# A change to a kernel

A Trainium2 kernel in raw Bass. Each change is traced through the code before it is run; then its result is given, and at the end why.

## The inputs

From the reference program:

~~~python
D_MODEL = 1024
BATCH = 1
SEQ = 256
DEPTH = 2
HEAD_DIM = 64
POOL_WINDOWS = (2, 4, 8, 16)
POOL_GROUPS = 4
POOL_GROUP_DIM = 64
POOL_WIDTH = POOL_GROUPS * POOL_GROUP_DIM
DIFF_HEADS = 4
DIFF_V_DIM = 2 * HEAD_DIM
DIFF_QK_WIDTH = DIFF_HEADS * 2 * HEAD_DIM
DIFF_WIDTH = DIFF_HEADS * DIFF_V_DIM
SB_HEADS = 4
SB_WIDTH = SB_HEADS * HEAD_DIM
FOX_HEADS = 4
FOX_WIDTH = FOX_HEADS * HEAD_DIM
N_BRANCHES = 4
BRANCH_WIDTHS = (POOL_WIDTH, DIFF_WIDTH, SB_WIDTH, FOX_WIDTH)
MIX_WIDTH = POOL_WIDTH + DIFF_WIDTH + SB_WIDTH + FOX_WIDTH
IN_SPLITS = (POOL_WIDTH,
             DIFF_QK_WIDTH, DIFF_QK_WIDTH, DIFF_WIDTH,
             SB_WIDTH, SB_WIDTH, SB_WIDTH,
             FOX_WIDTH, FOX_WIDTH, FOX_WIDTH, FOX_HEADS,
             N_BRANCHES * D_MODEL)
D_IN = sum(IN_SPLITS)
D_FF = -(-(8 * D_MODEL) // (3 * 256)) * 256
Q_BLOCK = 128
ROPE_THETA = 10000.0
NORM_EPS = 1e-6
kernel_name = 'hybrid_gated_parallel_mixers'
_drawn_inputs = setup_inputs
def setup_inputs(seed: int = 0) -> dict:
    key = jax.random.key(seed)
    ks = jax.random.split(key, 22)
    branch_row_scale = jnp.concatenate(
        [jnp.full((w,), w ** -0.5, jnp.float32) for w in BRANCH_WIDTHS])[:, None]
    return {
        'x': _normal(ks[0], (BATCH, SEQ, D_MODEL), 1.0),
        'attn_norm': 1.0 + _normal(ks[1], (DEPTH, D_MODEL), 0.02),
        'ffn_norm': 1.0 + _normal(ks[2], (DEPTH, D_MODEL), 0.02),
        'w_in': _normal(ks[3], (DEPTH, D_MODEL, D_IN), D_MODEL ** -0.5),
        'b_gate': _normal(ks[4], (DEPTH, N_BRANCHES, D_MODEL), 0.1),
        'b_forget': 3.0 + _normal(ks[5], (DEPTH, FOX_HEADS), 0.5),
        'pool_w': _normal(ks[6], (DEPTH, POOL_GROUPS, POOL_GROUP_DIM, POOL_GROUP_DIM), POOL_GROUP_DIM ** -0.5),
        'pool_scale': 1.0 + _normal(ks[7], (DEPTH, POOL_WIDTH), 0.02),
        'diff_q_norm': 1.0 + _normal(ks[8], (DEPTH, HEAD_DIM), 0.02),
        'diff_k_norm': 1.0 + _normal(ks[9], (DEPTH, HEAD_DIM), 0.02),
        'diff_subln': 1.0 + _normal(ks[10], (DEPTH, DIFF_V_DIM), 0.02),
        'lam_q1': _normal(ks[11], (DEPTH, HEAD_DIM), 0.1),
        'lam_k1': _normal(ks[12], (DEPTH, HEAD_DIM), 0.1),
        'lam_q2': _normal(ks[13], (DEPTH, HEAD_DIM), 0.1),
        'lam_k2': _normal(ks[14], (DEPTH, HEAD_DIM), 0.1),
        'fox_q_norm': 1.0 + _normal(ks[15], (DEPTH, HEAD_DIM), 0.02),
        'fox_k_norm': 1.0 + _normal(ks[16], (DEPTH, HEAD_DIM), 0.02),
        'w_branch': _normal(ks[17], (DEPTH, MIX_WIDTH, D_MODEL), 1.0) * branch_row_scale,
        'w_out': _normal(ks[18], (DEPTH, D_MODEL, D_MODEL), D_MODEL ** -0.5),
        'w_ffn_up': _normal(ks[19], (DEPTH, D_MODEL, 2 * D_FF), D_MODEL ** -0.5),
        'w_ffn_down': _normal(ks[20], (DEPTH, D_FF, D_MODEL), D_FF ** -0.5),
    }
def setup_inputs(seed=0):
    import zlib
    import numpy as np
    out = dict(_drawn_inputs(seed))
    spreads = {}
    factors = {'ffn_norm': 3.148,
     'pool_scale': 4.962,
     'diff_q_norm': 5.343,
     'diff_k_norm': 5.142,
     'diff_subln': 5.259,
     'lam_q1': 2.732,
     'lam_q2': 2.81,
     'lam_k2': 2.675,
     'fox_q_norm': 8.0,
     'fox_k_norm': 8.0}
    for name, (base, spread) in spreads.items():
        noise = np.random.default_rng([zlib.crc32(name.encode()), seed]).standard_normal(out[name].shape)
        drawn = base * np.exp(spread * noise) if base else spread * noise
        out[name] = __import__('jax').numpy.asarray(drawn.astype(out[name].dtype))
    for name, factor in factors.items():
        out[name] = (out[name] * factor).astype(out[name].dtype)
    return out
~~~

## The kernel

This version passes the check below. Parts that the changes do not touch are left out, as marked.

~~~python
import math
from contextlib import ExitStack
import numpy as np
import concourse.bass as bass
from concourse import mybir
F32 = mybir.dt.float32
F32R = mybir.dt.float32r
BF16 = mybir.dt.bfloat16
I32 = mybir.dt.int32
ALU = mybir.AluOpType
ACT = mybir.ActivationFunctionType
AX_X = mybir.AxisListType.X
P = 128
TT = 2
SEQ = TT * P
DEPTH = 2
D = 1024
KD = D // P
HD = 64
NC = 512
# ... lines 21 to 70 left out
U = len(UNITS)
# ... lines 72 to 88 left out
def timetable(*entries):
    table = {}
    for slot, stage, *args in entries:
# ... lines 92 to 102 stand in the diff
BIAS_AT = [G0 + 1 + 4 * g for g in range(8)]
PE_MID = {0: [("tr_norm", "attn", 1, 0), ("tr_norm", "attn", 1, 1)],
# ... lines 105 to 108 left out
def stage_parts(stage, *args):
    if stage == "tr_norm":
        which, t, b = args
        return [((stage, which, t, b), "ABTO"[2 * t + b])]
    if stage == "tr_qk":
        return [((stage, args[0], t), QK_BANKS[args[0]][t]) for t in range(TT)]
    if stage == "tr_ss":
# ... lines 116 to 122 stand in the diff
    if stage == "scores":
        kind, h = args
        return [((stage, kind, h), "AB")]
# ... lines 126 to 130 left out
STAGE_EVENTS = [e for e, _ in stage_parts(*PE_NEXT)]
# ... lines 132 to 134 left out
QUAD = 32
NQUAD = P // QUAD
FF_BLOCKS = [4] * NPAIR + [2]
FF_DONE = [FIRST[("ffu", _p)] + 4 for _p in range(NPAIR)] + [LAST["fflast"] + 1]
FF_TURN = [_u + 1 for _u in FF_DONE[:-1]] + [FF_DONE[-1] + 4]
TURN_AT = {"dq": 16, "fox": 33, "diff": 48}
# ... lines 141 to 147 stand in the diff
        SPREAD_AT.setdefault(_u, []).append((_s, _way))
for _s, _at in PROBS_AT.items():
    for _u, _way in zip(_at, ("probs_out", "probs_back")):
        SPREAD_AT.setdefault(_u, []).append((_s, _way))
for _p, _u in enumerate(FF_TURN):
    for _a in range(NQUAD):
# ... lines 154 to 175 stand in the diff
    (41, "maxima", "fox", 0), (41, "pv_evac", "diff", 2), (41, "softmax", "fox", 0), (41, "probs_turn", "fox", 0),
    (44, "gate", 3), (45, "pv_evac", "diff", 3), (46, "diff_norm"), (46, "turn", "diff"), (47, "maxima", "fox", 1),
    (48, "softmax", "fox", 1), (48, "probs_turn", "fox", 1), (49, "gate", 4), (49, "pool_evac_b"), (52, "gate", 5),
# ... lines 179 to 222 left out
def constant_blocks():
    q = np.arange(P)
    key, col = q[:, None], q[None, :]
    blocks = {}
    blocks["ident"] = np.eye(P)
# ... lines 228 to 234 stand in the diff
    ang = np.arange(SEQ, dtype=np.float32)[:, None] * inv[None, :]
    cos, sin = np.cos(ang), np.sin(ang)
    cc = np.concatenate([cos, cos], 1).reshape(TT, P, HD)
    ss = np.concatenate([-sin, sin], 1).reshape(TT, P, HD)
# ... lines 239 to 241 left out
    blocks["lam"] = np.tile(np.array(lam), (P, 1))
    blocks["one_minus_lam"] = np.tile(1.0 - np.array(lam), (P, 1))
# ... lines 244 to 250 left out
def build(nc, x, attn_norm, ffn_norm, w_in, b_gate, w_branch, w_out, w_ffn_up, w_ffn_down, consts, params, turned_x, out):
# ... lines 252 to 258 left out
    with ExitStack() as ctx:
        def sb(name, shape, dt=F32, stack=ctx, align=32):
            return stack.enter_context(nc.sbuf_tensor(name, shape, dt, align_bytes=align))
        event_order, more_in_first = {}, {}
        first_norm = {("norm", "attn", t, b): 4 * (b + 1) for t in range(TT) for b in range(2)}
        def signal(name, events, more=0):
            events = list(events)
            semaphore = ctx.enter_context(nc.semaphore(name))
            event_order[id(semaphore)] = {e: i + 1 for i, e in enumerate(events)}
            more_in_first[id(semaphore)] = more
            assert len(event_order[id(semaphore)]) == len(events)
            return semaphore
        def nth(semaphore, layer, event):
            order_in_layer = event_order[id(semaphore)]
            if layer == 0 and event in first_norm:
                return first_norm[event]
            return layer * len(order_in_layer) + order_in_layer[event] + more_in_first[id(semaphore)]
        def sem(name):
            return ctx.enter_context(nc.semaphore(name))
# ... lines 278 to 281 left out
        hT = [sb("hT_hi", [P, KD, SEQ], F32R, align=LINE), sb("hT_lo", [P, KD, SEQ], F32R, align=LINE)]
# ... lines 283 to 289 stand in the diff
        lamv = parameters[:, 4 * HD:8 * HD].rearrange("p (n d) -> p n d", n=4)
# ... lines 291 to 306 left out
        mixing = ExitStack()
        oT = [sb("oT_hi", [P, 10, SEQ], F32R, mixing, LINE), sb("oT_lo", [P, 10, SEQ], F32R, mixing, LINE)]
        queries = [sb(f"queries_{part}", [P, 4, SEQ], F32R, mixing, LINE) for part in ("hi", "lo")]
# ... lines 310 to 318 stand in the diff
        o_d = sb("o_d", [P, TT, 4, P], F32, mixing)
        v_s = sb("v_s", [P, TT, 256], F32, mixing)
# ... lines 321 to 325 left out
        forgetsT = {"fq": queries[0][:, 2, :], "fk": keys[0][:, 2, :]}
        sb1 = sb("sb1", [P, 2, 384], F32, mixing)
        sb2 = sb("sb2", [P, 2, 384], F32, mixing)
# ... lines 329 to 334 stand in the diff
        ffn_area = ExitStack()
        aT = [sb("aT_hi", [P, KF, SEQ], F32R, ffn_area, LINE), sb("aT_lo", [P, KF, SEQ], F32R, ffn_area, LINE)]
        ffn_area.close()
        def scratch(t, n, width=512):
            return wide[:, t, 2048 + n * 512:2048 + n * 512 + width]
        XN, TA, TB, SQ = range(4)
        def xn(which, t):
            at, width = {"dq": (2048, 512), "dk": (0, 512), "fq": (512, 256), "fk": (768, 256), "fox": (512, 512)}[which]
            return wide[:, t, at:at + width]
        pool_u = [v_s[:, t, :] for t in range(TT)]
        pooledT = foxes["fq"][:, :, :]
        first_gain = wide[:, 0, 0:KD]
        first_x = wide[:, 0, KD:KD + KD * SEQ].rearrange("p (k q) -> p k q", k=KD)
        def hn(t):
            return wide[:, t, 0:D]
        gain_row = {"ffn": wide[:, 0, D:2 * D], "attn": wide[:, 1, D:2 * D]}
# ... lines 351 to 358 left out
        normed_place = (quads(wide[:, 0, 0:D]), quads(wide[:, 1, 0:D]))
        unused = (quads(o_d[:, :, :, :].rearrange("p t h d -> p (t h d)")), quads(probs_room[:, 0:D]))
        def turning(stage):
# ... lines 362 to 370 stand in the diff
        def spread_columns(stage, t, blocks):
            return turning(stage)[1][:, :, t, blocks[0]:blocks[1], :].rearrange("p g k q -> p k g q")
        def by_quads(part, blocks, t):
# ... lines 374 to 378 left out
        def c(name):
            a, w = ccol[name]
            return con[:, a:a + w]
        bulk = ctx.enter_context(nc.psum_tensor("bulk", [P, 2, TT, NC], F32))
        bankAB = ctx.enter_context(nc.psum_tensor("bankAB", [P, 2, NC], F32))
        bankT = ctx.enter_context(nc.psum_tensor("bankT", [P, NC], F32))
        bankO = ctx.enter_context(nc.psum_tensor("bankO", [P, NC], F32))
        bank = {"A": bankAB[:, 0, :], "B": bankAB[:, 1, :], "T": bankT[:, :], "O": bankO[:, :]}
# ... lines 387 to 394 left out
        stage_done = signal("stage_done", STAGE_EVENTS, -2 * TT)
        lhs_hi = signal("lhs_hi", evac_events(ACT_ORDER), KD - 2 - 2 * TT)
        lhs_lo = signal("lhs_lo", evac_events(DVE_ORDER), KD - 2 * TT)
# ... lines 398 to 409 left out
        act_step, vec_step, pool_step = sem("act_step"), sem("vec_step"), sem("pool_step")
# ... lines 411 to 414 left out
        u_ready = signal("u_ready", range(TT))
        forget_in = signal("forget_in", range(TT))
# ... lines 417 to 419 left out
        turned = [(w, t) for w in ("dq", "dk") for t in range(TT)] + ["fq", "fk"]
        qkT_ready = signal("qkT_ready", turned)
        forgetsT_ready = signal("forgetsT_ready", ["both"])
        qkT_hi = signal("qkT_hi", turned)
# ... lines 424 to 433 stand in the diff
        maxed = signal("maxed", jobs)
        exped = signal("exped", jobs)
        probs_ready = signal("probs_ready", jobs)
# ... lines 437 to 457 left out
        block_turned = signal("block_turned", turned_stages)
# ... lines 459 to 470 stand in the diff
            else:
                engine.wait_ge(block_spread, 16 * NQUAD * NQUAD * nth(block_spread, layer, stage))
        def wait_probs(engine, layer, job):
            engine.wait_ge(probs_back, 16 * NQUAD * nth(probs_back, layer, job))
        def rows_to_dram(engine, layer, stage):
            if layer:
                wait_spread(engine, layer - 1, stage)
            engine.wait_ge(block_turned, nth(block_turned, layer, stage))
            engine.dma_start(dram_rows[stage].rearrange("a r b x -> (a r) b x"),
                             turning(stage)[0].rearrange("p b t k q -> p b (t k q)")).then_inc(rows_out, 16)
        def rows_from_dram(engine, layer, stage):
            engine.wait_ge(rows_out, 16 * nth(rows_out, layer, stage))
# ... lines 483 to 485 left out
        def probs_to_dram(engine, layer, job):
            if layer:
                wait_probs(engine, layer - 1, job)
            engine.wait_ge(probs_turned, nth(probs_turned, layer, job))
            engine.dma_start(dram_probs[job].rearrange("a r b x -> (a r) b x"),
                             probs_turning[job].rearrange("p (b x) -> p b x", b=NQUAD)).then_inc(probs_out, 16)
        def probs_from_dram(engine, layer, job):
            if job in (("diff", 2), ("diff", 3)):
                engine.wait_ge(probsT_ready, nth(probsT_ready, layer, job[1] - 2))
            if job == ("fox", 1):
                engine.wait_ge(stage_done, nth(stage_done, layer, ("pv", "diff", 3)))
            engine.wait_ge(probs_out, 16 * nth(probs_out, layer, job))
            for b in range(NQUAD):
                engine.dma_start(probs_spread[job][b * QUAD:(b + 1) * QUAD, :].rearrange("p (a x) -> p a x", a=NQUAD),
                                 dram_probs[job][:, :, b, :].rearrange("a r x -> r a x")).then_inc(probs_back, 16)
        def wait_item(engine, layer, name, t):
            if t == 0 and name in EARLY:
                engine.wait_ge(early_done, nth(early_done, layer, name))
            else:
                engine.wait_ge(unit_done, nth(unit_done, layer, LAST[name]))
# ... lines 506 to 515 left out
        def _(sp):
            filled = [0] * RAW
            def load_unit(g):
# ... lines 519 to 523 left out
                rows = weights[matrix][layer, k * P:(k + 2) * P, :].rearrange("(k p) n -> p k n", p=P)
# ... lines 525 to 539 left out
            tiles = w_in[0, 2 * P:4 * P, OFF["dq"]:OFF["dq"] + NC].rearrange("(k p) n -> k p n", p=P)
# ... lines 541 to 610 left out
            def count_step():
                steps[0] += 1
                return steps[0]
# ... lines 614 to 676 left out
        def _(act):
            steps = [0]
            def count_step():
                steps[0] += 1
                return steps[0]
# ... lines 682 to 735 left out
            def qk_evac(layer, which):
# ... lines 737 to 745 left out
            def pool_evac_a(layer):
                act.wait_ge(stage_done, nth(stage_done, layer, ("pool_a",)))
                act.activation(pooledT, bank["T"].rearrange("p (n q) -> p n q", n=2), ACT.Copy).then_inc(pooled, 1)
            def pool_evac_b(layer):
# ... lines 750 to 752 left out
            def ss(layer):
                act.wait_ge(y_ready["attn"], nth(y_ready["attn"], layer, "y"))
                for t in range(TT):
                    wait_item(act, layer, "ss", t)
                    src = item_bank(layer, ITEM_AT["ss"], t)
                    act.activation(scratch(t, SQ), src, ACT.Copy, scale=y_attn[:, t:t + 1]).then_inc(ss_staged, 1)
            def ss_evac(layer):
                for t in range(TT):
                    act.wait_ge(stage_done, nth(stage_done, layer, ("tr_ss", t)))
                    src = bank["TO"[t]].rearrange("p (k q) -> p k q", k=4)
# ... lines 763 to 768 stand in the diff
                        .then_inc(v_ready, 1)
            def pf(layer):
                for t in range(TT):
# ... lines 772 to 790 stand in the diff
            def svfq(layer):
                act.wait_ge(normed, nth(normed, layer, ("dk", 1)))
                fox_staged(layer, "fq", "svfq", 256, v_s)
            def fkfv(layer):
                fox_staged(layer, "fk", "fkfv", 0, v_f)
            def fox_evac(layer, which):
                wait_spread(act, layer, "fox")
                at = 2 * ("fq", "fk").index(which)
                for t in range(TT):
                    last = act.activation(by_quads(qT[which][0], (0, 2), t), spread_columns("fox", t, (at, at + 2)), ACT.Copy)
                last.then_inc(qkT_hi, 1)
            def forget_evac(layer):
# ... lines 803 to 805 left out
            def softmax(layer, kind, h):
# ... lines 807 to 809 left out
                for b, m in (("A", 0), ("B", 1)):
                    act.activation(expd[:, m, P:P + SEQ], bank[b][:, P:P + SEQ], ACT.Exp, bias=nmx[:, m:m + 1],
                                   accum_out=den[:, m:m + 1])
                    last = act.activation(expd[:, m, 0:P], bank[b][:, 0:P], ACT.Exp, bias=nmx[:, 2 + m:3 + m],
                                          accum_out=den[:, 2 + m:3 + m])
                last.then_inc(exped, 1)
            def probs_evac(layer, kind, h):
# ... lines 817 to 826 left out
            def diff_evac(layer, t):
                wait_spread(act, layer, "diff")
                lhs_part(layer, ("diff", t), by_quads(oT[0], (2, 6), t), spread_columns("diff", t, (0, 4)), gsub)
            def sigmoid(layer, n, t):
# ... lines 831 to 833 left out
            def merged_evac(layer, j):
# ... lines 835 to 838 left out
            def ff_gate(layer, p):
# ... lines 840 to 842 left out
                for t in range(TT):
# ... lines 844 to 846 left out
                    act.activation(ff_tmp(t, p, width), item_bank(layer, ITEM_AT[item], t)[:, 0:width],
                                   ACT.Sigmoid, scale=y_ffn[:, t:t + 1]).then_inc(ff_sig, 1)
            def act_evac(layer, p):
                wait_spread(act, layer, ("act", p))
                for t in range(TT):
                    lhs_part(layer, ("act", p, t), by_quads(aT[0], act_blocks(p), t), spread_columns(("act", p), t, (0, FF_BLOCKS[p])))
# ... lines 853 to 866 stand in the diff
            act.dma_start(raw[:, 0, 0, :], w_in[0, 0:P, OFF["dq"]:OFF["dq"] + NC]).then_inc(first_tile_loaded[0], 16)
            act.dma_start(raw[:, 0, 1, :], w_in[0, P:2 * P, OFF["dq"]:OFF["dq"] + NC]).then_inc(raw_loaded[0], 16)
            act.preload_act_table_set("natural_log_exp_and_others")
            for u in range(2):
# ... lines 871 to 874 left out
                act.activation(w_hi[:, u, 0, :], raw[:, u, 0, :], ACT.Copy).then_inc(first_tile_ready, 1)
                loaded[u] += 16
                act.wait_ge(raw_loaded[u], loaded[u])
                act.activation(w_hi[:, u, 1, :], raw[:, u, 1, :], ACT.Copy).then_inc(hi_ready, 1)
# ... lines 879 to 900 left out
        def _(vec):
            steps = [0]
            def count_step():
                steps[0] += 1
                return steps[0]
# ... lines 906 to 1016 left out
            def fox_forget(layer):
# ... lines 1018 to 1027 left out
            def cum_evac(layer):
                vec.wait_ge(stage_done, nth(stage_done, layer, ("cum",)))
# ... lines 1030 to 1032 left out
                vec.wait_ge(vec_step, count_step())
                vec.tensor_tensor(low.bitcast(F32R), cumulated, high, ALU.subtract).then_inc(vec_step, 1)
                vec.wait_ge(vec_step, count_step())
                vec.tensor_scalar(forgets["fk"][:, :, :, 2:4], forgets["fq"][:, :, :, 0:2], -1.0, None, ALU.mult) \
                    .then_inc(forget_out, 1)
            def pool_evac_b(layer):
                vec.wait_ge(lhs_hi, nth(lhs_hi, layer, ("pool", 1)))
# ... lines 1040 to 1053 stand in the diff
                    high, low = (by_quads(part, (0, 4), t) for part in qT[which])
                    if which in TURN_AT:
# ... lines 1056 to 1058 left out
                    vec.tensor_tensor(low, src, high.bitcast(F32), ALU.subtract).then_inc(qkT_ready, 1)
            def fox_evac(layer, which):
                vec.wait_ge(qkT_hi, nth(qkT_hi, layer, which))
                at = 2 * ("fq", "fk").index(which)
                for t in range(TT):
                    high, low = (by_quads(part, (0, 2), t) for part in qT[which])
                    last = vec.tensor_tensor(low, spread_columns("fox", t, (at, at + 2)), high.bitcast(F32), ALU.subtract)
                last.then_inc(qkT_ready, 1)
            def ss_evac(layer):
# ... lines 1068 to 1075 left out
            def sb_evac(layer, pair):
                lhs_rest(layer, ("sb", pair), oT[1][:, 6 + pair, :], bank["O"][:, 0:SEQ], oT[0][:, 6 + pair, :])
            def maxima(layer, kind, h):
# ... lines 1079 to 1105 left out
                        vec.tensor_scalar(probs_of["fox"][i][:, P:P + SEQ], expd[:, i, P:P + SEQ], r[:, i:i + 1], None, ALU.mult)
                        last = vec.tensor_scalar(probs_of["fox"][i][:, 0:P], expd[:, i, 0:P],
                                                 r[:, 2 + i:3 + i], None, ALU.mult)
# ... lines 1109 to 1112 left out
                    vec.tensor_copy(o_d[:, :, h, :], bank["O"][:, 0:SEQ].rearrange("p (t d) -> p t d", t=TT)) \
# ... lines 1114 to 1148 left out
                    vec.scalar_tensor_tensor(out=wide[:, t, g * NC:(g + 1) * NC], in0=item_bank(layer, ITEM_AT[("gate", g)], t),
                                             scalar=y_attn[:, t:t + 1], in1=bias[:, g % 2, :], op0=ALU.mult,
                                             op1=ALU.add).then_inc(gate_ready, 1)
# ... lines 1152 to 1177 left out
            def turn_blocks(layer, stage, ready, event, source):
                vec.wait_ge(ready, nth(ready, layer, event))
                turned, _, blocks = turning(stage)
                for t in range(TT):
                    last = vec.transpose(turned[:, :, t, 0:blocks, :].rearrange("p g k q -> p k g q"),
                                         source(t).rearrange("p (k g q) -> p k g q", g=NQUAD, q=QUAD))
                last.then_inc(block_turned, 1)
            def turn(layer, stage):
# ... lines 1186 to 1191 left out
            def probs_turn(layer, kind, h):
# ... lines 1193 to 1195 left out
                elif layer:
                    vec.wait_ge(probs_out, 16 * nth(probs_out, layer - 1, jobs[-1]))
                n = len(probs_of[kind])
                turned = probs_turning[kind, h].rearrange("p (g i k q) -> p i k g q", g=NQUAD, i=n, k=3)
                for i in range(n):
                    last = vec.transpose(turned[:, i, :, :, :], probs_of[kind][i].rearrange("p (k g q) -> p k g q", g=NQUAD, q=QUAD))
                last.then_inc(probs_turned, 1)
            def act_turn(layer, p):
                turn_blocks(layer, ("act", p), ff_ready, (p, 1), lambda t: ff_act(t, p, FF_BLOCKS[p] * P))
            def act_evac(layer, p):
                for t in range(TT):
                    lhs_rest(layer, ("act", p, t), by_quads(aT[1], act_blocks(p), t),
                             spread_columns(("act", p), t, (0, FF_BLOCKS[p])), by_quads(aT[0], act_blocks(p), t))
# ... lines 1209 to 1222 stand in the diff
                    vec.wait_ge(first_tile_hi, k + 1)
                else:
                    vec.wait_ge(lhs_hi, k - 1)
                vec.scalar_tensor_tensor(out=hT[1][:, k, :], in0=first_x[:, k, :], scalar=first_gain[:, k:k + 1],
                                         in1=hT[0][:, k, :].bitcast(F32), op0=ALU.mult, op1=ALU.subtract).then_inc(lhs_lo, 1)
# ... lines 1228 to 1236 left out
            for g in range(DEPTH * U):
                layer, u = divmod(g, U)
                if g == FIRST["dk"]:
# ... lines 1240 to 1248 stand in the diff
                        continue
# ... lines 1250 to 1258 left out
            vec.tensor_tensor(xs, item_bank(DEPTH - 1, ITEM_AT[("down", 1)], 1), xs, ALU.add).then_inc(vec_step, 1)
            vec.wait_ge(vec_step, count_step())
# ... lines 1261 to 1265 left out
        def _(pe):
            identity = c("ident")
            last_read = {b: None for b in "ABTO"}
            def take(banks, *freed):
                for b in banks:
                    if last_read[b] is not None:
                        sig, layer, event = last_read[b]
                        pe.wait_ge(sig, nth(sig, layer, event))
                    last_read[b] = freed
# ... lines 1275 to 1278 left out
            def product_pair(halves, start, stop):
                for a_part, b_part in ((0, 0), (0, 1), (1, 0)):
                    for dst, a, b in halves:
                        ins = pe.matmul(dst, a[a_part], b[b_part], start=start and a_part + b_part == 0,
                                        stop=stop and a_part == 1, skip_group_check=True)
                return ins
# ... lines 1285 to 1314 left out
            def cum(layer):
                pe.wait_ge(forget_out, nth(forget_out, layer, "softplus"))
                take("T", forget_out, layer, "aug")
                sp = fg[:, 4, :]
# ... lines 1319 to 1321 left out
            def pool_a(layer):
# ... lines 1323 to 1332 left out
                ins.then_inc(stage_done, 1)
            def pool_b(layer):
                pe.wait_ge(pooled, nth(pooled, layer, "pooled"))
                take("T", lhs_lo, layer, ("pool", 1))
                for pr in range(2):
                    ins = pe.matmul(bank["T"][:, pr * SEQ:(pr + 1) * SEQ], poolw[:, pr, :], pooledT[:, pr, :],
                                    start=(pr == 0), stop=True, skip_group_check=True)
                ins.then_inc(stage_done, 1)
            def sb_scores(layer, pair):
# ... lines 1342 to 1377 stand in the diff
                pe.wait_ge(masks_ready, 1)
                q, k = ("dq", "dk") if kind == "diff" else ("fq", "fk")
# ... lines 1380 to 1384 left out
                rows = [slice(i * HD, (i + 1) * HD) for i in range(2)]
# ... lines 1386 to 1397 left out
                for i in range(2):
                    b = bank["AB"[i]]
                    diagonal = b.rearrange("p (k q) -> p k q", k=4)[:, 0:3:2, :]
# ... lines 1401 to 1403 left out
            def pv(layer, kind, h):
# ... lines 1405 to 1413 left out
                else:
                    wait_probs(pe, layer, (kind, h))
                    blocks = probs_blocks((kind, h))
# ... lines 1417 to 1421 left out
                    for i, (o, v) in enumerate(halves):
                        ins = pe.matmul(o[:, P:SEQ], v_f[:, 1, v], blocks[:, i, 2, :, :], start=False, stop=True,
                                        skip_group_check=True)
                ins.then_inc(stage_done, 1)
            def tr_merged(layer, j):
                for t in range(TT):
                    pe.wait_ge(merged_ready, nth(merged_ready, layer, (j, t)))
                    name = ("AB", "TO")[j][t]
                    take(name, lhs_lo, layer, ("merged", j, t))
                    for k in range(4):
# ... lines 1432 to 1438 stand in the diff
                if kind == "branch":
                    event = (("pool", k) if k < 2 else ("diff", t) if k < 6 else ("sb", k - 6) if k < 8 else ("fox", k - 8))
# ... lines 1441 to 1609 left out
~~~

## The check

Each version is built for the chip and then run in the instruction-level simulator with its race detector on. The run must end, and the outputs must be finite and agree with the reference within bounds. A version can fail by a data race, a semaphore race, a deadlock, NaN or inf, wrong values, a read of memory that it has not written, or a refusal by the build. The simulator fills memory that was never written with NaN and refuses most reads of bytes that still belong to an earlier tile.

## Change 1, to the kernel above

~~~diff
--- before.py
+++ after.py
@@ -92,11 +92,11 @@
         table.setdefault(slot, []).append((stage, *args))
     return table
 MIXING_PE = [
-    (9, "tr_ss"), (14, "sb_scores", 0), (18, "sb_sums", 0), (20, "sb_out", 0), (20, "sb_scores", 1), (23, "sb_sums", 1),
-    (24, "tr_qk", "dk"), (25, "sb_out", 1), (25, "scores", "diff", 0), (30, "scores", "diff", 1), (35, "cum"),
-    (35, "scores", "diff", 2), (35, "pv", "diff", 0), (37, "scores", "diff", 3), (37, "tr_forget"), (42, "pv", "diff", 1),
-    (42, "scores", "fox", 0), (42, "pv", "diff", 2), (45, "pv", "diff", 3), (45, "pool_a"), (47, "scores", "fox", 1),
-    (47, "pool_b"), (56, "pv", "fox", 0), (56, "pv", "fox", 1), (68, "tr_merged", 0), (73, "tr_merged", 1)]
+    (9, "tr_ss"), (14, "sb_scores", 0), (20, "sb_scores", 1), (24, "tr_qk", "dk"), (25, "sb_out", 0),
+    (25, "scores", "diff", 0), (30, "sb_out", 1), (30, "scores", "diff", 1), (35, "cum"), (35, "scores", "diff", 2),
+    (35, "pv", "diff", 0), (37, "scores", "diff", 3), (37, "tr_forget"), (42, "pv", "diff", 1), (42, "scores", "fox", 0),
+    (42, "pv", "diff", 2), (45, "pv", "diff", 3), (45, "pool_a"), (47, "scores", "fox", 1), (47, "pool_b"),
+    (56, "pv", "fox", 0), (56, "pv", "fox", 1), (68, "tr_merged", 0), (73, "tr_merged", 1)]
 _PE = [(0, "tr_norm", "attn", 0, 1)] + MIXING_PE + [(F0, "tr_norm", "ffn", 0, 1)]
 _PE.sort(key=lambda e: e[0])
 PE_TIMETABLE = timetable(*_PE)
@@ -116,7 +116,7 @@
         return [((stage, t), "TO"[t]) for t in range(TT)]
     if stage in ("cum", "pool_a", "pool_b", "tr_forget"):
         return [((stage,), "T")]
-    if stage in ("sb_scores", "sb_sums"):
+    if stage == "sb_scores":
         return [((stage, args[0]), "AB")]
     if stage == "sb_out":
         return [((stage, args[0]), "O")]
@@ -141,7 +141,8 @@
 SPREAD_AT = {}
 ROWS_AT = {"dq": (20, 20), "fox": (36, 37), "diff": (50, 51)}
 BY_DRAM = tuple(ROWS_AT)
-PROBS_AT = {("diff", 0): (31, 32), ("diff", 1): (35, 36), ("diff", 2): (40, 41), ("diff", 3): (42, 43), ("fox", 0): (45, 47),
+STICKS = [("sb", pair) for pair in range(2)]
+PROBS_AT = {("sb", 0): (23, 24), ("sb", 1): (26, 27), ("diff", 0): (31, 32), ("diff", 1): (35, 36), ("diff", 2): (40, 41), ("diff", 3): (42, 43), ("fox", 0): (45, 47),
             ("fox", 1): (51, 52)}
 for _s, _at in ROWS_AT.items():
     for _u, _way in zip(_at, ("out", "back")):
@@ -154,22 +155,22 @@
         SPREAD_AT.setdefault(_u + AHEAD + _a, []).append((("act", _p), _a))
 EARLY = [name for g, size in GROUPS.items() for name, last in LAST.items() if g <= last < g + size]
 MIXING_ACT = [
-    (4, "qk_norm", "dq"), (8, "ss"), (10, "ss_evac"), (11, "lambda_sums"), (14, "qk_norm", "dk"), (14, "sb_logs", 0),
-    (14, "sb_split", 0), (16, "sb_weights", 0), (19, "svfq"), (20, "sb_logs", 1), (21, "sb_split", 1), (21, "sb_evac", 0),
-    (21, "fkfv"), (22, "sb_weights", 1), (23, "qk_evac", "dq"), (24, "qk_evac", "dk"), (25, "sb_evac", 1), (25, "dv"),
-    (27, "softmax", "diff", 0), (30, "pf"), (30, "fox_forget"), (32, "softmax", "diff", 1), (34, "probs_evac", "diff", 0),
-    (36, "softmax", "diff", 2), (37, "forget_evac"), (38, "softmax", "diff", 3), (39, "fox_evac", "fq"),
-    (39, "fox_evac", "fk"), (41, "probs_evac", "diff", 1), (42, "probs_evac", "diff", 2), (42, "softmax", "fox", 0),
-    (44, "probs_evac", "diff", 3), (46, "pool_evac_a"), (46, "sigmoid", 0, 0), (48, "softmax", "fox", 1),
-    (48, "sigmoid", 0, 1), (48, "sigmoid", 1, 0), (48, "sigmoid", 1, 1), (49, "pool_evac_b"), (53, "sigmoid", 2, 1),
-    (53, "sigmoid", 2, 0), (55, "diff_evac", 1), (55, "diff_evac", 0), (56, "pv_evac", "fox", 0), (56, "pv_evac", "fox", 1),
-    (60, "sigmoid", 3, 0), (61, "sigmoid", 3, 1), (69, "merged_evac", 0), (72, "merged_evac", 1)]
+    (4, "qk_norm", "dq"), (8, "ss"), (10, "ss_evac"), (11, "lambda_sums"), (14, "qk_norm", "dk"), (14, "sb_breaks", 0),
+    (19, "svfq"), (20, "sb_breaks", 1), (21, "fkfv"), (23, "qk_evac", "dq"), (24, "qk_evac", "dk"), (25, "dv"),
+    (26, "sb_evac", 0), (27, "softmax", "diff", 0), (30, "pf"), (30, "fox_forget"), (31, "sb_evac", 1),
+    (32, "softmax", "diff", 1), (34, "probs_evac", "diff", 0), (36, "softmax", "diff", 2), (37, "forget_evac"),
+    (38, "softmax", "diff", 3), (39, "fox_evac", "fq"), (39, "fox_evac", "fk"), (41, "probs_evac", "diff", 1),
+    (42, "probs_evac", "diff", 2), (42, "softmax", "fox", 0), (44, "probs_evac", "diff", 3), (46, "pool_evac_a"),
+    (46, "sigmoid", 0, 0), (48, "softmax", "fox", 1), (48, "sigmoid", 0, 1), (48, "sigmoid", 1, 0), (48, "sigmoid", 1, 1),
+    (49, "pool_evac_b"), (53, "sigmoid", 2, 1), (53, "sigmoid", 2, 0), (55, "diff_evac", 1), (55, "diff_evac", 0),
+    (56, "pv_evac", "fox", 0), (56, "pv_evac", "fox", 1), (60, "sigmoid", 3, 0), (61, "sigmoid", 3, 1), (69, "merged_evac", 0),
+    (72, "merged_evac", 1)]
 MIXING_DVE = [
     (3, "qk_sums", "dq"), (5, "row_mean"), (5, "qk_norm", "dq"), (7, "lambda_sums"), (7, "ss_evac"), (10, "lambdas"),
-    (14, "qk_norm", "dk"), (14, "sb_mask", 0), (14, "sb_split", 0), (16, "turn", "dq"), (19, "sb_mask", 1),
-    (20, "sb_split", 1), (22, "sb_evac", 0), (23, "qk_evac", "dq"), (24, "qk_evac", "dk"), (25, "sb_evac", 1),
-    (25, "maxima", "diff", 0), (27, "softmax", "diff", 0), (27, "probs_turn", "diff", 0), (29, "pf"), (29, "fox_norm"),
-    (29, "fox_forget"), (30, "maxima", "diff", 1), (32, "softmax", "diff", 1), (32, "probs_turn", "diff", 1), (32, "gate", 0),
+    (14, "qk_norm", "dk"), (16, "turn", "dq"), (19, "sb_weights", 0), (19, "sb_turn", 0), (22, "sb_weights", 1),
+    (22, "sb_turn", 1), (23, "qk_evac", "dq"), (24, "qk_evac", "dk"), (25, "maxima", "diff", 0), (26, "sb_evac", 0),
+    (27, "softmax", "diff", 0), (27, "probs_turn", "diff", 0), (29, "pf"), (29, "fox_norm"), (29, "fox_forget"),
+    (30, "maxima", "diff", 1), (31, "sb_evac", 1), (32, "softmax", "diff", 1), (32, "probs_turn", "diff", 1), (32, "gate", 0),
     (32, "cum_evac"), (33, "maxima", "diff", 2), (33, "turn", "fox"), (36, "pv_evac", "diff", 0), (36, "gate", 1),
     (37, "softmax", "diff", 2), (37, "probs_turn", "diff", 2), (37, "maxima", "diff", 3), (39, "softmax", "diff", 3),
     (39, "probs_turn", "diff", 3), (39, "fox_evac", "fq"), (39, "fox_evac", "fk"), (40, "gate", 2), (41, "pv_evac", "diff", 1),
@@ -228,7 +229,6 @@
     blocks["causal"] = np.where(col > key, NEG, 0.0)
     blocks["strict_neg"] = np.where(key >= col, NEG, 0.0)
     blocks["minus_upto"] = (key <= col) * -1.0
-    blocks["minus_from"] = (key >= col) * -1.0
     blocks["minus_ones"] = -np.ones((P, P))
     half = HD // 2
     inv = np.float32(10000.0) ** (-np.arange(half, dtype=np.float32) / np.float32(half))
@@ -283,7 +283,6 @@
         wide = sb("wide", [P, TT, 4 * D])
         con = sb("con", [P, ncol])
         masks = sb("masks", [P, 3, P], BF16)
-        sums = sb("sums", [P, 2, P], F32R)
         bias = sb("bias", [P, 2, NC])
         parameters = sb("parameters", [P, NPARAM])
         gains = parameters[:, 0:4 * HD].rearrange("p (n d) -> p n d", n=4)
@@ -310,9 +309,6 @@
         keys = [sb(f"keys_{part}", [P, 4, SEQ], F32R, mixing) for part in ("hi", "lo")]
         qT = {"dq": queries, "dk": keys, "fq": queries, "fk": keys}
         sT = keys
-        sticks = ExitStack()
-        softplus = [sb(f"softplus_{part}", [P, 2, 384], F32R, sticks) for part in ("hi", "lo")]
-        sticks.close()
         v_d = sb("v_d", [P, TT, 512], F32, mixing)
         fox_gained = sb("fox_gained", [P, TT, 512], F32, mixing)
         foxes = {"fq": fox_gained[:, :, 0:256], "fk": fox_gained[:, :, 256:512]}
@@ -329,6 +325,7 @@
         expd = sb2
         probs_room = sb("probs_room", [P, 1152], F32, mixing)
         probs_diff = probs_room[:, 0:384]
+        stays, breaks = sb1, sb2
         probs_of = {"diff": [probs_diff[:, :]], "fox": [sb1[:, 0, :], sb1[:, 1, :]]}
         probsT = probs_room[:, 384:1152].rearrange("p (i q) -> p i q", i=2)
         mixing.close()
@@ -362,9 +359,13 @@
             kind = stage if isinstance(stage, str) else stage[0]
             blocks = FF_BLOCKS[stage[1]] if kind == "act" else 4
             return (*{"act": normed_place, "dq": unused, "diff": late, "merged": late}.get(kind, early), blocks)
-        probs_turning = {**{("diff", h): wide[:, 0, 3072 + 384 * (h % 2):3456 + 384 * (h % 2)] for h in range(4)},
+        flat = {"v_d": v_d[:, :, :].rearrange("p t d -> p (t d)"), "o_d": o_d[:, :, :, :].rearrange("p t h d -> p (t h d)"),
+                "fox_gained": fox_gained[:, :, :].rearrange("p t d -> p (t d)")}
+        probs_turning = {("sb", 0): flat["v_d"][:, 0:768], ("sb", 1): flat["o_d"][:, 0:768],
+                         **{("diff", h): wide[:, 0, 3072 + 384 * (h % 2):3456 + 384 * (h % 2)] for h in range(4)},
                          **{("fox", p): wide[:, 0, 3072:3840] for p in range(2)}}
-        probs_spread = {**{("diff", h): wide[:, h % 2, 2048:2432] for h in range(4)},
+        probs_spread = {("sb", 0): flat["fox_gained"][:, 0:768], ("sb", 1): probs_room[:, 384:1152],
+                        **{("diff", h): wide[:, h % 2, 2048:2432] for h in range(4)},
                         ("fox", 0): wide[:, 1, 3072:3840], ("fox", 1): probs_room[:, 384:1152]}
         def probs_blocks(job):
             return probs_spread[job].rearrange("p (g i k q) -> p i k g q", g=NQUAD, i=1 if job[0] == "diff" else 2, k=3)
@@ -424,10 +425,7 @@
         sT_hi = signal("sT_hi", range(TT))
         ss_staged = signal("ss_staged", range(TT))
         sT_ready = signal("sT_ready", range(TT))
-        sb_ln = signal("sb_ln", range(2))
-        sb_sp = signal("sb_sp", range(2))
-        sb_hi = signal("sb_hi", range(2))
-        sb_lo = signal("sb_lo", range(2))
+        sb_broken = signal("sb_broken", range(2))
         sb_w = signal("sb_w", range(2))
         v_ready = signal("v_ready", [(v, t) for v in ("sv", "fv", "dv") for t in range(TT)])
         jobs = JOBS
@@ -459,12 +457,12 @@
         block_spread = signal("block_spread", spread_stages)
         rows_out = signal("rows_out", BY_DRAM)
         rows_back = signal("rows_back", BY_DRAM)
-        probs_turned = signal("probs_turned", jobs)
-        probs_out = signal("probs_out", jobs)
-        probs_back = signal("probs_back", jobs)
+        probs_turned = signal("probs_turned", STICKS + jobs)
+        probs_out = signal("probs_out", STICKS + jobs)
+        probs_back = signal("probs_back", STICKS + jobs)
         dram_rows = {stage: nc.dram_tensor(f"rows_{stage}", (NQUAD, QUAD, NQUAD, 2 * D // 8), F32, kind="Internal").ap() for stage in BY_DRAM}
         dram_probs = {(kind, h): nc.dram_tensor(f"probs_{kind}{h}", (NQUAD, QUAD, NQUAD, (1 if kind == "diff" else 2) * 96), F32, kind="Internal").ap()
-                      for kind, h in jobs}
+                      for kind, h in STICKS + jobs}
         def wait_spread(engine, layer, stage):
             if stage in BY_DRAM:
                 engine.wait_ge(rows_back, 16 * NQUAD * nth(rows_back, layer, stage))
@@ -763,6 +761,7 @@
                     act.activation(sT[0][:, 0:2, t * P:(t + 1) * P], src[:, 0:2, :], ACT.Copy, scale=HD ** -0.5)
                     act.activation(sT[0][:, 2:4, t * P:(t + 1) * P], src[:, 2:4, :], ACT.Copy).then_inc(sT_hi, 1)
             def dv(layer):
+                act.wait_ge(probs_out, 16 * nth(probs_out, layer, ("sb", 0)))
                 for t in range(TT):
                     wait_item(act, layer, "dv", t)
                     act.activation(v_d[:, t, :], item_bank(layer, ITEM_AT["dv"], t), ACT.Copy, scale=y_attn[:, t:t + 1]) \
@@ -772,19 +771,12 @@
                     act.wait_ge(forget_in, nth(forget_in, layer, t))
                     act.activation(pool_u[t], item_bank(layer, ITEM_AT["pf"], t)[:, 0:256], ACT.Copy,
                                    scale=y_attn[:, t:t + 1]).then_inc(u_ready, 1)
-            def sb_logs(layer, pair):
+            def sb_breaks(layer, pair):
                 act.wait_ge(stage_done, nth(stage_done, layer, ("sb_scores", pair)))
-                act.activation(sb1[:, :, :], bankAB[:, :, 0:384], ACT.Abs).then_inc(act_step, 1)
-                act.wait_ge(act_step, count_step())
-                act.activation(sb2[:, :, :], sb1[:, :, :], ACT.Exp, scale=-1.0).then_inc(act_step, 1)
-                act.wait_ge(act_step, count_step())
-                act.activation(sb1[:, :, :], sb2[:, :, :], ACT.Ln, bias=1.0).then_inc(sb_ln, 1)
-            def sb_split(layer, pair):
-                act.wait_ge(sb_sp, nth(sb_sp, layer, pair))
-                act.activation(softplus[0][:, :, :], sb2[:, :, :], ACT.Copy).then_inc(sb_hi, 1)
-            def sb_weights(layer, pair):
-                act.wait_ge(stage_done, nth(stage_done, layer, ("sb_sums", pair)))
-                act.activation(sb1[:, :, :], bankAB[:, :, 0:384], ACT.Exp).then_inc(sb_w, 1)
+                if pair:
+                    act.wait_ge(probs_turned, nth(probs_turned, layer, ("sb", pair - 1)))
+                act.activation(stays[:, :, :], bankAB[:, :, 0:384], ACT.Sigmoid, scale=-1.0)
+                act.activation(breaks[:, :, :], bankAB[:, :, 0:384], ACT.Sigmoid).then_inc(sb_broken, 1)
             def sb_evac(layer, pair):
                 act.wait_ge(stage_done, nth(stage_done, layer, ("sb_out", pair)))
                 lhs_part(layer, ("sb", pair), oT[0][:, 6 + pair, :], bank["O"][:, 0:SEQ])
@@ -853,14 +845,14 @@
             def nothing(*_):
                 pass
             stages = dict(residual=nothing, gain=nothing, squares=row_squares, norm_ffn=nothing, norm_evac=norm_evac,
-                          qk_norm=qk_norm, lambda_sums=lambda_sums, lambdas=nothing, pf=pf, sb_split=sb_split, maxima=nothing,
-                          sb_mask=nothing, fox_norm=nothing,
+                          qk_norm=qk_norm, lambda_sums=lambda_sums, lambdas=nothing, pf=pf, maxima=nothing,
+                          fox_norm=nothing,
                           fox_forget=fox_forget, qk_evac=qk_evac, cum_evac=nothing, pool_evac_a=pool_evac_a,
-                          pool_evac_b=pool_evac_b, ss=ss, ss_evac=ss_evac, sb_logs=sb_logs, svfq=svfq,
-                          sb_weights=sb_weights, sb_evac=sb_evac, forget_evac=forget_evac, fox_evac=fox_evac, fkfv=fkfv, dv=dv,
+                          pool_evac_b=pool_evac_b, ss=ss, ss_evac=ss_evac, svfq=svfq,
+                          sb_evac=sb_evac, forget_evac=forget_evac, fox_evac=fox_evac, fkfv=fkfv, dv=dv,
                           softmax=softmax, probs_evac=probs_evac, pv_evac=pv_evac, diff_norm=nothing,
                           diff_evac=diff_evac, gate=nothing, sigmoid=sigmoid, branch=nothing,
-                          merged_evac=merged_evac, ff_gate=ff_gate, ff_up=nothing, turn=nothing, probs_turn=nothing, act_turn=nothing, act_evac=act_evac)
+                          merged_evac=merged_evac, ff_gate=ff_gate, ff_up=nothing, sb_breaks=sb_breaks, sb_weights=nothing, sb_turn=nothing, turn=nothing, probs_turn=nothing, act_turn=nothing, act_evac=act_evac)
             def first_hi(k):
                 act.wait_ge(turned_x_loaded[k // 2], 16)
                 act.activation(hT[0][:, k, :], first_x[:, k, :], ACT.Copy, scale=first_gain[:, k:k + 1]).then_inc(lhs_hi, 1)
@@ -1040,14 +1032,22 @@
                 for pr in range(2):
                     lhs_rest(layer, ("pool", pr), oT[1][:, pr, :], bank["T"][:, pr * SEQ:(pr + 1) * SEQ], oT[0][:, pr, :],
                              psc[:, pr:pr + 1])
-            def sb_mask(layer, pair):
-                vec.wait_ge(sb_ln, nth(sb_ln, layer, pair))
-                vec.scalar_tensor_tensor(out=sb2[:, :, :], in0=bankAB[:, :, 0:384], scalar=0.0, in1=sb1[:, :, :],
-                                         op0=ALU.max, op1=ALU.add).then_inc(sb_sp, 1)
-            def sb_split(layer, pair):
-                vec.wait_ge(sb_hi, nth(sb_hi, layer, pair))
-                vec.tensor_tensor(softplus[1][:, :, :], sb2[:, :, :], softplus[0][:, :, :].bitcast(F32), ALU.subtract) \
-                    .then_inc(sb_lo, 1)
+            def sb_weights(layer, pair):
+                vec.wait_ge(sb_broken, nth(sb_broken, layer, pair))
+                for i in range(2):
+                    for part in (stays[:, i, 383:P:-1], stays[:, i, P - 1:0:-1]):
+                        last = vec.tensor_tensor_scan(part, part, part, 1.0, op0=ALU.mult, op1=ALU.min)
+                last.then_inc(vec_step, 1)
+                vec.wait_ge(vec_step, count_step())
+                vec.tensor_tensor(breaks[:, :, 0:383], breaks[:, :, 0:383], stays[:, :, 1:384], ALU.mult).then_inc(sb_w, 1)
+            def sb_turn(layer, pair):
+                vec.wait_ge(sb_w, nth(sb_w, layer, pair))
+                if pair:
+                    vec.wait_ge(rows_out, 16 * nth(rows_out, layer, "dq"))
+                turned = probs_turning["sb", pair].rearrange("p (g i k q) -> p i k g q", g=NQUAD, i=2, k=3)
+                for i in range(2):
+                    last = vec.transpose(turned[:, i, :, :, :], breaks[:, i, :].rearrange("p (k g q) -> p k g q", g=NQUAD, q=QUAD))
+                last.then_inc(probs_turned, 1)
             def qk_evac(layer, which):
                 for t in range(TT):
                     vec.wait_ge(qkT_hi, nth(qkT_hi, layer, (which, t)))
@@ -1209,14 +1209,14 @@
             def nothing(*_):
                 pass
             stages = dict(qk_sums=qk_sums, row_mean=row_mean, residual=residual, gain=gain, squares=nothing, norm_ffn=norm_ffn, norm_evac=norm_evac,
-                          qk_norm=qk_norm, lambda_sums=lambda_sums, lambdas=lambdas, pf=pf_items, sb_split=sb_split, maxima=maxima,
+                          qk_norm=qk_norm, lambda_sums=lambda_sums, lambdas=lambdas, pf=pf_items, maxima=maxima,
                           fox_forget=fox_forget, qk_evac=qk_evac, cum_evac=cum_evac, pool_evac_a=nothing,
-                          pool_evac_b=pool_evac_b, ss=nothing, ss_evac=ss_evac, sb_logs=nothing, svfq=nothing,
-                          sb_mask=sb_mask, fox_norm=fox_norm,
-                          sb_weights=nothing, sb_evac=sb_evac, forget_evac=nothing, fox_evac=fox_evac, fkfv=nothing, dv=nothing,
+                          pool_evac_b=pool_evac_b, ss=nothing, ss_evac=ss_evac, svfq=nothing,
+                          fox_norm=fox_norm,
+                          sb_evac=sb_evac, forget_evac=nothing, fox_evac=fox_evac, fkfv=nothing, dv=nothing,
                           softmax=softmax, probs_evac=nothing, pv_evac=pv_evac, diff_norm=diff_norm,
                           diff_evac=diff_evac, gate=gate, sigmoid=nothing, branch=branch,
-                          merged_evac=merged_evac, ff_gate=ff_gate, ff_up=ff_up, turn=turn, probs_turn=probs_turn, act_turn=act_turn, act_evac=act_evac)
+                          merged_evac=merged_evac, ff_gate=ff_gate, ff_up=ff_up, sb_breaks=nothing, sb_weights=sb_weights, sb_turn=sb_turn, turn=turn, probs_turn=probs_turn, act_turn=act_turn, act_evac=act_evac)
             vec.memset(warm[:, :], 0.0).then_inc(warm_ready, 1)
             def first_lo(k):
                 if k < 2:
@@ -1240,9 +1240,7 @@
                     vec.wait_ge(consts_loaded, 16)
                 if g == MASKS_AT:
                     for i, name in enumerate(("ident", "causal", "strict_neg")):
-                        vec.tensor_copy(masks[:, i, :], c(name))
-                    for i, name in enumerate(("minus_from", "minus_ones")):
-                        last = vec.tensor_copy(sums[:, i, :], c(name))
+                        last = vec.tensor_copy(masks[:, i, :], c(name))
                     last.then_inc(masks_ready, 1)
                 for stage, *args in DVE_TIMETABLE.get(u, ()):
                     if g < 2 and stage in ("norm_evac", "gain") or (stage, *args) == NORM_AHEAD:
@@ -1342,36 +1340,27 @@
                 pe.wait_ge(masks_ready, 1)
                 for t in range(TT):
                     pe.wait_ge(sT_ready, nth(sT_ready, layer, t))
-                take("AB", sb_w, layer, pair)
+                take("AB", sb_broken, layer, pair)
                 rows = [slice(i * HD, (i + 1) * HD) for i in range(2)]
-                product_pair([(bank["AB"[i]][:, 0:SEQ], [part[r, 2 + pair, 0:P] for part in sT],
-                               [part[r, pair, :] for part in sT]) for i, r in enumerate(rows)], True, False)
-                product_pair([(bank["AB"[i]][:, SEQ:SEQ + P], [part[r, 2 + pair, P:SEQ] for part in sT],
-                                     [part[r, pair, P:SEQ] for part in sT]) for i, r in enumerate(rows)], False, False)
+                product_pair([(bank["AB"[i]][:, P:P + SEQ], [part[r, pair, P:SEQ] for part in sT],
+                               [part[r, 2 + pair, :] for part in sT]) for i, r in enumerate(rows)], True, False)
+                product_pair([(bank["AB"[i]][:, 0:P], [part[r, pair, 0:P] for part in sT],
+                               [part[r, 2 + pair, 0:P] for part in sT]) for i, r in enumerate(rows)], False, False)
                 for i in range(2):
                     diagonal = bank["AB"[i]].rearrange("p (k q) -> p k q", k=4)[:, 0:3:2, :]
-                    ins = pe.matmul(diagonal, masks[:, 0, :], masks[:, 2:3, :].broadcast_to([P, 2, P]),
+                    ins = pe.matmul(diagonal, masks[:, 2, :], masks[:, 0:1, :].broadcast_to([P, 2, P]),
                                     start=False, stop=True, skip_group_check=True)
                 ins.then_inc(stage_done, 1)
-            def sb_sums(layer, pair):
-                pe.wait_ge(sb_lo, nth(sb_lo, layer, pair))
-                for i in range(2):
-                    b = bank["AB"[i]]
-                    for part in softplus:
-                        sp = part[:, i, :]
-                        pe.matmul(b[:, 0:SEQ + P], sums[:, 0, :], sp[:, :], start=False, stop=False, skip_group_check=True)
-                        ins = pe.matmul(b[:, P:SEQ], sums[:, 1, :], sp[:, SEQ:SEQ + P], start=False, stop=part is softplus[1],
-                                        skip_group_check=True)
-                ins.then_inc(stage_done, 1)
             def sb_out(layer, pair):
-                pe.wait_ge(sb_w, nth(sb_w, layer, pair))
+                wait_probs(pe, layer, ("sb", pair))
+                blocks = probs_blocks(("sb", pair))
                 pe.wait_ge(v_ready, nth(v_ready, layer, ("sv", 1)))
                 take("O", lhs_lo, layer, ("sb", pair))
                 for i in range(2):
                     r, h = i * HD, 2 * pair + i
-                    pe.matmul(bank["O"][r:r + HD, 0:SEQ], v_s[:, 0, h * HD:(h + 1) * HD], sb1[:, i, 0:SEQ],
+                    pe.matmul(bank["O"][r:r + HD, 0:SEQ], v_s[:, 0, h * HD:(h + 1) * HD], blocks[:, i, 0:2, :, :],
                               start=True, stop=False, skip_group_check=True)
-                    ins = pe.matmul(bank["O"][r:r + HD, P:SEQ], v_s[:, 1, h * HD:(h + 1) * HD], sb1[:, i, SEQ:SEQ + P],
+                    ins = pe.matmul(bank["O"][r:r + HD, P:SEQ], v_s[:, 1, h * HD:(h + 1) * HD], blocks[:, i, 2, :, :],
                                     start=False, stop=True, skip_group_check=True)
                 ins.then_inc(stage_done, 1)
             def scores(layer, kind, h):
@@ -1432,7 +1421,7 @@
                         ins = pe.transpose(bank[name][:, k * P:(k + 1) * P], merged(t)[:, (4 * j + k) * P:(4 * j + k + 1) * P], identity)
                     ins.then_inc(stage_done, 1)
             stages = dict(tr_norm=tr_norm, tr_qk=tr_qk, tr_forget=tr_forget, tr_ss=tr_ss, cum=cum, pool_a=pool_a, pool_b=pool_b,
-                          sb_scores=sb_scores, sb_sums=sb_sums, sb_out=sb_out, scores=scores, pv=pv,
+                          sb_scores=sb_scores, sb_out=sb_out, scores=scores, pv=pv,
                           tr_merged=tr_merged)
             def lhs_of(name, k, t):
                 kind = name if isinstance(name, str) else name[0]
~~~

### Trace

1. The diff, in order.
- MIXING_PE: `sb_sums` goes; `sb_out` 0 moves from slot 20 to 25, `sb_out` 1 from 25 to 30.
- `stage_parts`: `sb_sums` leaves banks A and B.
- `STICKS`, `PROBS_AT`: DMA out/back slots, sb 0 at (23, 24), sb 1 at (26, 27).
- MIXING_ACT: `sb_breaks` at 14 and 20; `sb_evac` at 26 and 31.
- MIXING_DVE: `sb_weights` and `sb_turn` at 19 and 22; `sb_evac` at 26 and 31.
- Constants: `minus_from`, `sums`, `softplus` removed; `stays, breaks = sb1, sb2`.
- `probs_turning` and `probs_spread`: sb uses `v_d`, `o_d`, `fox_gained`, `probs_room[:, 384:1152]`.
- Semaphores: `sb_broken` replaces four; `probs_turned/out/back` gain two events per layer.
- `dv` gains a wait; new ACT and DVE bodies; stage dicts; masks copy.
- PE: `sb_scores` swaps operands, `sb_out` reads `blocks`.

2. Scores layout. `part[r, pair, P:SEQ]` is now stationary and `part[r, 2 + pair, :]` moving, so query rows sit on partitions. Columns 0:128 are query block 0 by key block 0; 128:384 are query block 1 by keys 0..255. Is the mask transposed correctly? A matmul computes `lhsT.T @ rhs`, so `masks[:, 2, :]` against the identity gives `strict_neg.T`: entry [q, key] is NEG where key >= q. `0:3:2` selects blocks 0 and 2, the two diagonals. `start` is true only on the first product into the bank, and the later columns find their bits clear. This closes.

3. The scan. `stays` holds sigmoid(-s). Is mult followed by min a cumulative product? With start 1.0 the first output is min(p, p); later min(p*state, p) = p*state, because state is at most 1. `383:P:-1` covers 383..129 and `P - 1:0:-1` covers 127..1. The product uses `breaks[c] * stays[c+1]`: c = 128 takes 129, c = 382 takes 383. c = 127 takes unscanned 128, but key 127 is masked for every query of block 0, so `breaks` is 0 there. Element 383 is masked as well. The weights agree with the old exp(s - sum of softplus). `vec_step` stands between the scans and the product, and `sb_w` between the product and the transpose. Values close.

4. The turn. 4*2*3*32 = 768 columns. Partition a*32+r, block b of `turned` holds `breaks[a*32+q][k*128 + b*32+r]`. The DMA out has rows of 4 by 192, matching the DRAM shape's 2*96. Coming back, partition b*32+r, block a holds key b*32+r against query a*32+q. `blocks[:, i, 0:2]` gives 256 query columns over key block 0, `blocks[:, i, 2]` gives query block 1 over key block 1. These match `v_s[:, 0]` and `v_s[:, 1]`. Shapes and types close.

5. `sb1` and `sb2` across pairs. `sb_breaks` 1 overwrites both; it waits for `probs_turned` of sb 0, which follows the scans and the transpose on VectorE. ACT `softmax` at 27 later overwrites `sb2` after VectorE's `maxima` at 25, itself behind `sb_turn` 1 at 22, so the turn is issued well before it. No fault shown here.

6. `v_d` and `o_d`. `sb_turn` 0 fills `v_d`; `dv` waits `probs_out` for sb 0, 16*1 in layer 0, before overwriting. `sb_turn` 1 fills `o_d`, which the dq turn also used; it waits `rows_out` for dq. `pv_evac` diff 0 writes `o_d` only after PE passed `sb_out` 1, which waits `probs_back` of sb 1, which follows the DMA out. Both close.

7. `fox_gained`. The sb 0 DMA fills it and `sb_out` 0 reads it at 25. `fox_norm` stands at VectorE slot 29, behind `sb_evac` 0 at 26, whose data come from `sb_out` 0. That order closes. Whether `fox_staged` touches it sooner lies in omitted lines.

8. `probs_room`. The dq spread occupies columns 0:1024 and is read by `qk_evac` dq at slot 23 on both engines. The sb 1 DMA writes 384:1152, overlapping 640 columns. Does it wait for those reads? `probs_from_dram` for sb waits only `probs_out`, whose chain runs to `sb_turn` 1 at VectorE slot 22, one slot before `qk_evac`. The raw-tile waits of the SP queue at index 27 might order it; those lines are left out. This stays a suspicion. The same omission leaves sb 0 and sb 1 sharing `probs_back` with no printed SP wait for sb 0's own count between them.

9. What rode with the old early `sb_out`? It reads `v_s`, and `pool_u = [v_s[:, t, :] for t in range(TT)]` shares those bytes. ACT's `pf` writes them:
`act.activation(pool_u[t], item_bank(layer, ITEM_AT["pf"], t)[:, 0:256], ACT.Copy, ...)`
after only `act.wait_ge(forget_in, nth(forget_in, layer, t))`.
Formerly ACT ran `sb_evac` 1 at 25, waiting on `stage_done` of `sb_out` 1, before `pf` at 30. Now ACT runs `pf` at 30 and `sb_evac` 1 at 31. Is there another order?

10. Test through VectorE, which supplies `forget_in`. Its order is `sb_evac` 0 (26), `softmax` and `probs_turn` diff 0 (27), `pf` (29), `fox_norm`, `fox_forget` (29), `maxima` diff 1 (30), `sb_evac` 1 (31). Everything at 29 precedes its wait on `sb_out` 1. The body of `pf_items` is left out, but it is unchanged, and the old schedule gave it no need to wait for `sb_out` 1.

11. Test through PE. Could the pf product itself come after `sb_out` 1? Gates are evacuated at VectorE slots 32, 36, 40, four units each, so gate 0 appears to start near unit 28 and the pf product to end before it. `sb_out` 1 is placed at PE slot 30, so pf's bank is finished earlier and `forget_in` can rise while PE has not begun `sb_out` 1. PE there waits `probs_back` of sb 1, a DRAM round trip that nothing on the `pf` path waits for. So ACT may overwrite `v_s[:, t, 128:256]` while PE reads `v_s[:, 0, h*HD:...]`, h = 2, 3, for pair 1. Pair 0 is safe: ACT `sb_evac` 0 at 26 precedes `pf`. The Trainium skill's overview says engines run in parallel and synchronise only through semaphores, so the read and the write are unordered.

12. Deadlock. `sb_breaks` 1 needs `sb_turn` 0, which needs `sb_breaks` 0. `sb_scores` 1 takes AB after `sb_broken` 0. `sb_turn` 1 needs dq rows out at 20, behind the turn at 16. `sb_out` 0 at 25 needs DMA slot 24, which needs the turn at 19. No cycle appears.

13. Weighing. The arithmetic, layouts and counts hold. The write of `pool_u` over `v_s` against pair 1's `sb_out` lost its order when `sb_out` 1 moved to PE slot 30 and `sb_evac` 1 behind `pf`; it occurs in layer 0 and does not depend on the omitted SP lines. The `probs_room` overlap is a second, less certain race, and the shared `probs_back` a third. A data race on SBUF is the forecast; wrong values would be its consequence.

Verdict before the run: it fails with a data race (chance of passing: 8 in 100).

### Result

The version failed with a data race.

~~~text
RaceCondition: Single-core race (core 0)
WRITE(v_s) without proper synchronization with prior op READ(v_s) which is PE instruction #471, but this WRITE is only synchronized with PE instructions through #458.
Prior Instruction I-5064 :  PE Matmult wait:S[lhs_lo]>=9 out=[dt.float32@bankO_set:[[512, 64], [1, 256]]] in=[dt.float32@probs_room_set+384:[[1152, 128], [32, 2], [192, 4], [1, 32]], dt.float32@v_s_set+128:[[512, 128], [1, 64]]] start_tensor_calc=True stop_tensor_calc=False tile_size=(128, 64) tile_position=(0, 0) 
Current Instruction I-1452 : ACT Activation wait:S[forget_in]>=1 out=[dt.float32@v_s_set:[[512, 128], [1, 256]]] in=[dt.float32@bulk_set:[[2048, 128], [1, 256]], 0, dt.float32@y_attn_set:[[2, 128], [1, 1]], 0] func=ActivationFunctionType.Copy  update:S[u_ready]++1
~~~

## Trying a fix

Steps 9 to 11 found the reported fault: the ACT write of `v_s` in I-1452 is `pf` after `forget_in` 1, and PE #471, I-5064, is `sb_out` 1 reading `v_s_set+128`; ACT is ordered only through PE #458. ACT needs `stage_done` of `sb_out` 1 before `pf`. Step 8's `probs_room` overlap gets a wait too.

~~~diff
--- before.py
+++ after.py
@@ -94,5 +94,5 @@
 MIXING_PE = [
     (9, "tr_ss"), (14, "sb_scores", 0), (20, "sb_scores", 1), (24, "tr_qk", "dk"), (25, "sb_out", 0),
-    (25, "scores", "diff", 0), (30, "sb_out", 1), (30, "scores", "diff", 1), (35, "cum"), (35, "scores", "diff", 2),
+    (25, "scores", "diff", 0), (28, "sb_out", 1), (30, "scores", "diff", 1), (35, "cum"), (35, "scores", "diff", 2),
     (35, "pv", "diff", 0), (37, "scores", "diff", 3), (37, "tr_forget"), (42, "pv", "diff", 1), (42, "scores", "fox", 0),
     (42, "pv", "diff", 2), (45, "pv", "diff", 3), (45, "pool_a"), (47, "scores", "fox", 1), (47, "pool_b"),
@@ -489,4 +489,6 @@
                              probs_turning[job].rearrange("p (b x) -> p b x", b=NQUAD)).then_inc(probs_out, 16)
         def probs_from_dram(engine, layer, job):
+            if job == ("sb", 1):
+                engine.wait_ge(qkT_ready, nth(qkT_ready, layer, ("dq", 1)))
             if job in (("diff", 2), ("diff", 3)):
                 engine.wait_ge(probsT_ready, nth(probsT_ready, layer, job[1] - 2))
@@ -768,4 +770,5 @@
                         .then_inc(v_ready, 1)
             def pf(layer):
+                act.wait_ge(stage_done, nth(stage_done, layer, ("sb_out", 1)))
                 for t in range(TT):
                     act.wait_ge(forget_in, nth(forget_in, layer, t))
~~~

The ACT wait puts both `pool_u` writes behind the last `v_s` read. `sb_out` 1 moves to PE slot 28, in case this wait could close a cycle through `fox_forget` at DVE 29 and ACT 30. The `qkT_ready` wait orders the second DMA behind both engines' dq reads. The shared `probs_back` and left-out `fox_staged` could still hide a fault; a semaphore race is the main remaining risk. Chance of passing: 62 in 100.

The patched version passed the check.

The run confirms that the patched version has no fault the checker finds; it was not run on a chip. The wait in `pf` cures the fault. The move to slot 28, made for a cycle guessed from left-out `fox_forget` lines, and the `qkT_ready` wait were not tested alone and may be more order than needed. Given up are the overlap of `pf` with `sb_out` 1 and two slots of room for the DRAM round trip. Placing `sb_evac` 1 before `pf` on ACT would supply the same order.

## Why change 1 failed

The rule, from the message and the overview page of the Trainium skill: engines are ordered only by semaphores. Before the change, ACT ran `(25, "sb_evac", 1)` ahead of `(30, "pf")`, and that stage's wait on `stage_done` for `("sb_out", 1)` protected the reuse of `v_s`.

A chip can be harmed: PE also waits for a DRAM round trip there, and a late read takes pool values for pair 1's v.

The trace in hindsight. Steps 9 to 11 decided the verdict, and the order that they find missing is the one the message reports. Step 11's dating of the pf product, before a gate 0 that "appears to start near unit 28", was a guess; the message confirms only the missing order. Steps 7 and 8 rested on left-out lines. The patched version keeps the shared `probs_back` with no wait added between sb 0 and sb 1, and the checker finds no race there, so step 13's third race is not borne out in it. The `probs_room` overlap got a wait of its own, so the patched run alone does not tell whether step 13's second race was real. Neither settles anything about a chip.

To carry over. When a stage that waits on a consumer is moved later on its engine, list the later writes on that engine that its wait also ordered, and check every alias of the consumer's operand, here `pool_u` over `v_s`.
